# A change to a kernel

A Trainium2 kernel in Tile. Each change is traced through the code before it is run; then its result is given, and at the end why.

## The inputs

From the reference program:

~~~python
D_MODEL = 1024
BATCH = 1
SEQ = 1024
DEPTH = 1
MEM_LEN = 256
MIX_W = 512
N_BRANCH = 3
S5_GROUP_CH = 16
S5_GROUPS = MIX_W // S5_GROUP_CH
S5_STATE = 64
GLA_HEADS = 4
GLA_DK = 64
GLA_DV = 128
GLA_GATE_RANK = 16
GLA_TAU = 16.0
GLA_CHUNK = 64
ATT_GROUPS = ((128, 1), (512, 4), (2048, 16))
ATT_HEADS_PER_GROUP = 4
N_ATT_HEADS = ATT_HEADS_PER_GROUP * len(ATT_GROUPS)
ATT_HEAD_DIM = MIX_W // ATT_HEADS_PER_GROUP
ATT_BLOCK = 128
ALIBI_MAX_EXP = 8.0
X_HEADS = 4
X_HEAD_DIM = D_MODEL // X_HEADS
D_FF = 4 * D_MODEL
RMS_EPS = 1e-6
PROJ_WIDTHS = (MIX_W,
               GLA_HEADS * GLA_DK,
               GLA_HEADS * GLA_DK,
               GLA_HEADS * GLA_DV,
               GLA_GATE_RANK,
               GLA_HEADS * GLA_DV,
               N_ATT_HEADS * ATT_HEAD_DIM,
               N_ATT_HEADS * ATT_HEAD_DIM,
               N_ATT_HEADS * ATT_HEAD_DIM,
               N_BRANCH * D_MODEL)
D_IN = sum(PROJ_WIDTHS)
~~~

The reference program's inputs, by name, type and shape:

~~~text
x: float32 [1, 1024, 1024]
mem: float32 [1, 256, 1024]
g_mix: float32 [1, 1024]
w_in: float32 [1, 1024, 9744]
s5_a_re: float32 [1, 32, 64]
s5_a_im: float32 [1, 32, 64]
s5_log_step: float32 [1, 32]
s5_b_re: float32 [1, 32, 64, 16]
s5_b_im: float32 [1, 32, 64, 16]
s5_c_re: float32 [1, 32, 16, 64]
s5_c_im: float32 [1, 32, 16, 64]
s5_d: float32 [1, 512]
w_glu: float32 [1, 512, 512]
b_glu: float32 [1, 512]
w_gla_gate: float32 [1, 16, 256]
b_gla_gate: float32 [1, 256]
g_gla_out: float32 [1, 128]
w_branch: float32 [1, 3, 512, 1024]
w_out: float32 [1, 1024, 1024]
g_mem: float32 [1024]
g_cross: float32 [1, 1024]
w_xq: float32 [1, 1024, 1024]
w_xkv: float32 [1, 1024, 2048]
w_xo: float32 [1, 1024, 1024]
g_mlp: float32 [1, 1024]
w_up: float32 [1, 1024, 4096]
w_down: float32 [1, 4096, 1024]
g_final: float32 [1024]
~~~

## The kernel

This version passes the check below. Parts that the changes do not touch are left out, as marked.

~~~python
import math
from contextlib import ExitStack
import numpy as np
import concourse.bass as bass
import concourse.tile as tile
from concourse import mybir
F32 = mybir.dt.float32
F32R = mybir.dt.float32r
U8 = mybir.dt.uint8
AF = mybir.ActivationFunctionType
ALU = mybir.AluOpType
AX = mybir.AxisListType
PSUM = bass.MemoryType.PSUM
DRAM = bass.MemoryType.DRAM
P = 128
D = 1024
SEQ = 1024
NT = SEQ // P
KD = D // P
FF = 4096
MEM = 256
EPS = 1e-6
# ... lines 23 to 26 left out
NCH = SEQ // L5
# ... lines 28 to 30 left out
NI = 6
# ... lines 32 to 34 left out
OUT = (NT, P, KD, P)
NWAIT = 2
NSUB = 2
S5_SAVED = {"GTr": [4, 128], "GTi": [4, 128], "CLr": [576], "CLi": [576], "Tz": [8, 128], "ctab": [516], "stab": [516]}
# ... lines 39 to 45 stand in the diff
GLA_LV = (0, 2, 4, 6)
GLA_OUT = (0, 2, 4, 5, 7, 9)
GLA_O1 = 4
GLA_PER = 16
GATES_EARLY = [(1, j) for j in range(4)] + [(0, j) for j in range(4)] + [(2, 0)]
MARKS = []
class Sides:
    def __init__(self):
        self.live = []
    def add(self, gen, rate):
        s = [gen, rate, 0.0]
        self.live.append(s)
        return s
    def tick(self, w=1.0):
        for s in list(self.live):
            s[2] += s[1] * w
            while s[2] >= 1.0 and s in self.live:
                s[2] -= 1.0
                self._step(s)
    def _step(self, s):
        try:
            next(s[0])
        except StopIteration:
            self.live.remove(s)
    def finish(self, s):
        while s in self.live:
            self._step(s)
def body(tc, I, out, dbg=None, stop=None):
    nc = tc.nc
    PE, V, S, G, SP = nc.tensor, nc.vector, nc.scalar, nc.gpsimd, nc.sync
    es = ExitStack()
    uid = [0]
    def T(pool, shape, tag, dt=F32, bufs=None):
        uid[0] += 1
        return pool.tile(shape, dt, tag=tag, name=f"{tag}_{uid[0]}", bufs=bufs)
    def tap(name, ap):
        if dbg is not None and name in dbg:
# ... lines 83 to 89 left out
    cst = es.enter_context(pool("cst"))
    wp = es.enter_context(pool("wp"))
    slot = es.enter_context(pool("slot"))
    ev = es.enter_context(pool("ev"))
# ... lines 94 to 99 left out
    def qtile(shape):
        return T(pq, shape, "q")
    def tt(eng, o, a, b, op):
        return eng.tensor_tensor(out=o, in0=a, in1=b, op=op)
    def mul(o, a, b, eng=None):
        return tt(eng or V, o, a, b, ALU.mult)
    def add(o, a, b, eng=None):
        return tt(eng or V, o, a, b, ALU.add)
    def sub(o, a, b, eng=None):
        return tt(eng or V, o, a, b, ALU.subtract)
    def ts(o, a, s1, op0, s2=None, op1=None, eng=None):
        kw = {} if op1 is None else dict(op1=op1)
        return (eng or V).tensor_scalar(out=o, in0=a, scalar1=s1, scalar2=s2, op0=op0, **kw)
    def stt(o, a, s, b, op0, op1):
        return V.scalar_tensor_tensor(out=o, in0=a, scalar=s, in1=b, op0=op0, op1=op1)
    def act(o, a, f, **kw):
        return S.activation(o, a, f, **kw)
    def f(ap):
        return ap.bitcast(F32)
    def split(hi, lo, src, eng=None):
        S.copy(hi, src)
        sub(lo, src, f(hi), eng=eng)
    last = [""]
    def mark(nm):
        if dbg is not None:
            MARKS.append((nm, last[0]))
    def mm(o, l, r, start=True, stop=True):
        i = PE.matmul(o, l, r, start=start, stop=stop)
        last[0] = i.ins.name if hasattr(i, 'ins') else getattr(i, 'name', '')
    npool, close_n = open_pool("n0", side="right")
    xs = []
    def p0_x(t, q):
        x = T(npool, [P, KD, P], "x", bufs=4)
        q.dma_start(x, I["x"][t])
        xs.append(x)
    p0_x(0, SP)
    gv = T(cst, [P, 5, KD], "gv")
    G.dma_start(gv, I["c_g"])
# ... lines 138 to 146 stand in the diff
    V.memset(hsum, 0.0)
    V.memset(hsum[0:64, 0:1], 1.0)
    V.memset(hsum[64:128, 1:2], 1.0)
    def tr(o, a):
        n = a.shape[0]
        PE.transpose(o, a, ident[:n, :n])
    A_hi = T(slot, [P, KD * SEQ], "A_hi", F32R)
    A_lo = T(slot, [P, KD * SEQ], "A_lo", F32R)
    H = [a.rearrange("p (k n) -> p k n", k=KD) for a in (A_hi, A_lo)]
    H2 = [a.rearrange("p (h k n) -> p h k n", h=2, k=KD) for a in (A_hi, A_lo)]
    sides = Sides()
    state = {}
    blocks = []
    def plan(src):
        blocks.append(src if isinstance(src, list) else [src])
# ... lines 162 to 164 left out
    def win(c0, n=256):
        plan(kp(w_in[:, c0:c0 + n]))
# ... lines 167 to 190 left out
    for nm, nb in (("w_out", 4), ("w_xkv", 8), ("w_xq", 4), ("w_xo", 4)):
# ... lines 192 to 199 left out
    HB = 1056
    class Stream:
# ... lines 202 to 227 left out
        def begin(self, i):
# ... lines 229 to 232 left out
            hi = T(wp, [P, 2 * HB], "whi", F32R, bufs=2)
            lo = T(wp, [P, 2 * HB], "wlo", F32R, bufs=2)
# ... lines 235 to 238 left out
        def tick(self, eng=None):
            if self.todo:
                hi, lo, q, n = self.todo.pop(0)
                a = (q % 2) * n
                split(hi, lo, self.raw[0][:, a:a + n], eng)
                if q % 2:
                    self.raw.pop(0)
                    self.load()
        def next(self, ahead=True):
            i = self.i
            self.i += 1
            while self.todo:
                self.tick()
            if ahead:
                self.begin(i + 1)
            hi, lo, k, c = self.hl.pop(i)
            return [x[:, :k * c].rearrange("p (k c) -> p k c", k=k) for x in (hi, lo)]
    ws = Stream()
# ... lines 257 to 259 left out
    def defer(fn, n=1):
# ... lines 261 to 264 left out
    def spend(ns):
        clock[0] += ns
        while clock[0] >= TICK:
            clock[0] -= TICK
            clock[1] += 1
            while late and late[0][0] <= clock[1]:
                late.pop(0)[1]()
            if clock[1] % 2 == 0:
                ws.tick()
            sides.tick()
    def gemm(ps, lhs, rhs, K):
        for k in range(K):
# ... lines 277 to 279 left out
            for d in rh.shape[1:]:
                n *= d
            ns = max(107.0, n / 2.4)
            mm(ps, lh, rh, start=(k == 0), stop=False)
            mm(ps, lh, rl, start=False, stop=False)
            mm(ps, ll, rh, start=False, stop=(k == K - 1))
            if k < K - 1:
                spend(3 * ns)
        clock[0] += 3 * ns
    def both(fn):
        return lambda k: (fn(0, k), fn(1, k))
# ... lines 291 to 348 stand in the diff
    YB_d = [T(dr, [P, 4, SEQ], f"YB_d{x}", F32R) for x in range(2)]
    M1_d = T(dr, [KD, P, SEQ], "M1_d")
    s5_d = {n: [T(dr, [P] + w, f"{n}_d{q}") for q in range(4)] for n, w in S5_SAVED.items()}
    LR = T(gin, [P, NT, 16], "LR")
    def r_evac(j, t, ps):
# ... lines 354 to 364 stand in the diff
            o = (d0 + a) % P
            mul(rg[:, a:b], rg[:, a:b], gob[:, o:o + b - a], eng=G)
            a = b
        SP.dma_start(RG_d[:, t, d0:d0 + n], rg)
    rho = T(cst, [P, 16], "rho")
    def s5a(p, prm):
# ... lines 371 to 373 left out
        are, aim, lst, dD, i32, Br, Bi, Cr, Ci = prm
        yield
        D0 = T(p, [32, N, 16], "D0")
        mul(D0, dD.unsqueeze(2).to_broadcast([32, N, 16]), i32.unsqueeze(1).to_broadcast([32, N, 16]))
# ... lines 378 to 384 left out
        act(rho, er, AF.Exp, scale=8.0)
# ... lines 386 to 452 left out
        r2c, r2s, rc, rs = t_(), t_(), t_(), t_()
        V.tensor_copy(rc, cs)
        V.tensor_copy(rs, sn)
        for _ in range(3):
# ... lines 457 to 550 left out
    def late_loads():
# ... lines 552 to 558 left out
        SP.dma_start(s5prm[1], I["s5_a_im"])
        yield
        for x in range(2):
            SP.dma_start(s5prm[2][x * 64:(x + 1) * 64, :], I["s5_log_step"][x].partition_broadcast(64))
        yield
        SP.dma_start(s5prm[3], I["s5_d"])
        SP.dma_start(s5prm[4], I["c_id16"])
        yield
        for i, nm in enumerate(("s5_b_re", "s5_b_im", "s5_c_re", "s5_c_im")):
            SP.dma_start(s5prm[5 + i], I[nm])
# ... lines 569 to 571 left out
    for i in range(N_WARM):
        mm(wps[:, :P], ones, ones)
    def p1_gemm(t, j, i):
        w = w01[j]
        ps = mtile([P, 264])
        def lhs(k):
            for fn, x in plan1.get((i, k), []):
                fn(x)
# ... lines 580 to 597 stand in the diff
    next(lload)
    gemms = []
    for t in range(NT):
        gemms += [(t, j) for j in range(2 if t < NI else 1)]
    plan1 = {}
# ... lines 603 to 618 stand in the diff
        p1_gemm(t, j, i)
        if j == 0:
            next(lload, None)
    ws.begin(2)
    for _ in lload:
        pass
    V.tensor_copy(lmask, lm32)
    close_n()
    s5ap, close_s5a = open_pool("s5a", side="right")
    sd_s5a = sides.add(s5a(s5ap, s5prm), RATE["s5prep"])
    for t in range(NI, NT):
        for _ in range(4 // (NT - NI)):
            ws.tick()
        p1_gemm(t, 1, None)
    tap("hT_hi", f(A_hi))
    def fm(w, evac, rhs, nf=2, nh=2, K=KD, width=512, mid=None):
        for h in range(nh):
            for fi in range(nf):
                if h == 1 and fi == 0 and mid is not None:
                    mid()
                ps = mtile([P, width])
                gemm(ps, both(lambda x, k: w[x][:, k, fi * P:(fi + 1) * P]), both(lambda x, k: rhs(x, k, h)), K)
                evac(fi, h, ps)
    def fmH(w, evac):
        fm(w, evac, lambda x, k, h: H[x][:, k, h * 512:(h + 1) * 512])
    def tm(w, evac, lhs, n=256, K=KD, nt=NT, pre=None):
        for t in range(nt):
            if pre is not None:
                pre(t)
# ... lines 648 to 660 stand in the diff
            if qd > 3:
                return
            for n in names:
                two = n in ("Ut", "ctab", "stab")
                t = got[qd][n] = T(p, [P, 8, P] if n == "Ut" else [P] + S5_SAVED[n], n, bufs=2 if two else 1)
# ... lines 666 to 669 left out
        for _ in range(2):
            yield
        for qd in range(4):
            cur = got[qd]
# ... lines 674 to 676 left out
            for q in range(2):
                ps = qtile([P, 4, P])
# ... lines 679 to 681 left out
                cp(Ug[:, 4 * q:4 * q + 4, :], ps)
            yield
            SS = []
            for l in ("GTr", "GTi"):
                o = qtile([P, 4, P])
                for j in range(4):
                    for x in range(2):
                        mm(o[x * 64:(x + 1) * 64, j, :], cur[l][:, j, x * 64:(x + 1) * 64], Ug[:, 2 * j + x, :])
                SS.append(o)
                yield
            Sr, Si = SS
# ... lines 693 to 699 stand in the diff
            yield
            add(Vr, Vr, va, eng=G)
            mul(Vi, Si, c1)
            sub(Vi, Vi, vb)
            yield
            load(qd + 1, ("GTr", "GTi"))
            for v in (Vr, Vi):
                for j in range(4):
                    V.tensor_tensor_scan(out=v[:, j, :], data0=rho[:, j0 + j:j0 + j + 1].to_broadcast([P, NCH]),
                                         data1=v[:, j, :], initial=0.0, op0=ALU.mult, op1=ALU.add)
                yield
            load(qd + 1, ("ctab", "stab"))
            Xr, Xi = T(p, [P, 4, NCH], "Xr"), T(p, [P, 4, NCH], "Xi")
            m = NCH - 1
            c_, s_ = ctab[:, :, 1:NCH], stab[:, :, 1:NCH]
            G.memset(Xr[:, :, 0], 0.0)
            G.memset(Xi[:, :, 0], 0.0)
            mul(va[:, :, :m], Vi[:, :, :m], s_, eng=G)
            mul(vb[:, :, :m], Vi[:, :, :m], c_, eng=G)
# ... lines 719 to 740 left out
            for q in range(2):
# ... lines 742 to 744 left out
                hi, lo = (g_.rearrange("p (c t) -> p t c", t=L5)[:, 4 * q:4 * q + 4, :] for g_ in gh)
# ... lines 746 to 790 left out
    def gla(p, B, GQ, GK, GV):
# ... lines 792 to 795 left out
        def tpair(tp, base):
# ... lines 797 to 799 left out
            def at(tick, fn):
                ev_list.append((base + tick, len(ev_list), fn))
# ... lines 802 to 809 left out
            def e1():
                mul(s["Qe"], s["Qe"], q_)
                act(s["Ke"], s["Ke"], AF.Exp, scale=1.0 / 16)
            def e2():
# ... lines 814 to 816 left out
            def e3():
                s["dg"] = dg = qtile([P, 4, 2])
# ... lines 819 to 833 left out
            def level(li, Hh, l0):
                nb = 256 // (2 * Hh)
# ... lines 836 to 871 left out
            def outp(t, o0):
# ... lines 873 to 875 left out
                def oa():
# ... lines 877 to 882 left out
                    for hp in range(2):
                        for x in range(2):
                            h = 2 * hp + x
                            mm(pu[x * 64:(x + 1) * 64, hp, :], s["KeT"][:, t * 2 + hp, x * 64:(x + 1) * 64], GV[:, tg, h * P:(h + 1) * P])
                def ob():
                    rg = r["rg"] = T(p, [P, 512], "rg")
                    SP.dma_start(rg, RG_d[:, tg, :])
                    for hp in range(2):
                        for x in range(2):
                            o = slice(x * 64, (x + 1) * 64)
                            stt(St2[o, hp, x, :], St[o, hp, x, :], eEnd[o, hp, tg:tg + 1], r["pu"][o, hp, :], ALU.mult, ALU.add)
                    st = r["st"] = T(ev, [P, 8], "gst", bufs=2)
                    jk = T(ev, [P, 512], "e1", bufs=2)
                    for h in range(4):
                        act(jk[:, h * P:(h + 1) * P], r["po"][:, h, :], AF.Square, accum_out=st[:, h:h + 1])
                    rstd(st[:, 4:8], st[:, 0:4], P, 4)
                def oc():
                    o1 = r["o1"] = T(ev, [P, 4, P], "e2", bufs=2)
                    mul(o1, r["po"], r["st"][:, 4:8].unsqueeze(2).to_broadcast([P, 4, P]))
                def od():
                    o2 = r["o1"].rearrange("p h d -> p (h d)")
                    mul(o2, o2, r["rg"], eng=G)
                def oe():
                    pt = r["pt"] = qtile([P, 4, P])
# ... lines 907 to 914 stand in the diff
                for i, fn in enumerate((oa, ob, oc, od, oe, of)):
                    at(o0 + GLA_OUT[i], fn)
            o0 = GLA_L0 + GLA_SP * 6 + GLA_LV[3] + 1
            outp(0, o0)
# ... lines 919 to 923 left out
        for tick, _, fn in ev_list:
            while now < tick:
                now += 1
                yield
            fn()
# ... lines 929 to 952 stand in the diff
        fmH(ws.next(), gate_evac(n, j))
    mark("s5a_fin")
    sides.finish(sd_s5a)
    close_s5a()
    mark("v")
# ... lines 958 to 964 stand in the diff
        mark("gla_fin")
        close_gt()
        close_gin()
        ghp, state["close_gh"] = open_pool("gh")
        GH = state["GH"] = [T(ghp, [P, 4, SEQ], f"GH{x}", F32R) for x in range(2)]
        bgl = state["bgl"] = T(ghp, [P, 4], "bgl")
        s5p, close_s5 = open_pool("s5b")
        sd_p2[1] = RATE["s5b"]
        yield from s5b(s5p, GH)
# ... lines 974 to 976 left out
    sd_p2 = sides.add(p2(), 1.0)
    mark("gates")
    for n, j in GATES_EARLY[GV_AT:]:
        fmH(ws.next(), gate_evac(n, j))
    sides.finish(sd_p2)
    GH, bgl = (state[x] for x in ("GH", "bgl"))
    ypool, close_y = open_pool("yy")
    mark("glu")
    tap("GH_hi", f(GH[0]))
    YA = [T(ypool, [P, 4, SEQ], f"YA{x}", F32R) for x in range(2)]
    def glu_evac(fi, h, ps):
        sl = slice(h * 512, (h + 1) * 512)
        sg = T(ev, [P, 512], "e1", bufs=2)
        act(sg, ps, AF.Sigmoid, bias=bgl[:, fi:fi + 1])
        y = T(ev, [P, 512], "e2", bufs=2)
        add(y, f(GH[0][:, fi, sl]), f(GH[1][:, fi, sl]))
        mul(y, y, sg)
        defer(lambda: split(YA[0][:, fi, sl], YA[1][:, fi, sl], y))
    fm(ws.next(), glu_evac, lambda x, k, h: GH[x][:, k, h * 512:(h + 1) * 512], nf=4, K=4)
    tap("YA_hi", f(YA[0]))
    def yb_load():
        for k in range(4):
            for x in range(2):
                G.dma_start(GH[x][:, k, :], YB_d[x][:, k, :])
                yield
# ... lines 1002 to 1008 stand in the diff
        pre = {}
        def fetch(i):
            if i >= len(seq):
                return
            fi, h = seq[i]
# ... lines 1014 to 1020 stand in the diff
                m = src(fi, h)
            pre[i] = (lg, m)
        look = LOOK if src is None else 2
        w = ws.next()
        for i in range(look - 1):
            fetch(i)
        for i, (fi, h) in enumerate(seq):
            fetch(i + look - 1)
            lg, m = pre.pop(i)
            if sig is None:
                act(lg, lg, AF.Sigmoid)
            else:
                lg = sig(fi, h)
            ps = mtile([P, 512])
            gemm(ps, both(lambda x, k: w[x][:, k, fi * P:(fi + 1) * P]),
# ... lines 1036 to 1042 stand in the diff
            o = T(ev, [P, 512], "e2", bufs=2)
            mul(o, ps, lg)
            add(o, o, state["m0", fi, h], eng=G)
            SP.dma_start(M1_d[4 * j + fi, :, h * 512:(h + 1) * 512], o)
        return dst
    for j in range(2):
        branch(0, j, YA, None, dst0)
        if j == 0:
            sides.finish(sd_yb)
        branch(1, j, GH, None, dst1(j))
    close_y()
    state["close_gh"]()
    mark("att")
    o0pool, close_o0 = open_pool("o0", side="right")
    opool, close_o = open_pool("o12", side="right")
    apool, close_a = open_pool("att")
# ... lines 1059 to 1064 left out
    def att(ip, g, h, q, k, v, O, st):
# ... lines 1066 to 1073 left out
        def stA(h, b):
# ... lines 1075 to 1087 left out
            pr = T(apool, [P, 256], "pr", bufs=3)[:, :n]
            act(pr, nl, AF.Exp, scale=-1.0, bias=st[:, h, 0, b:b + 1], accum_out=st[:, h, 1, b:b + 1])
            res[h, b] = (pr, kc[0] // P, n // P)
        def stB(h, b):
            pr, kb, n = res[h, b]
# ... lines 1093 to 1122 left out
    def merge(ip, O):
        Lt = []
        for _ in range(MW):
# ... lines 1126 to 1139 left out
        for _ in range(MW):
# ... lines 1141 to 1166 left out
        for _ in range(MW):
# ... lines 1168 to 1178 left out
        for _ in range(MW):
# ... lines 1180 to 1197 left out
    QS = -(float(P) ** -0.5)
    def att_side(ip, g, h, q, k, v, O, Os, st):
        yield from att(ip, g, h, q, k, v, O, st)
# ... lines 1201 to 1205 left out
    for ip in range(2):
        Os_prev, Os = Os, []
        for g in range(3):
            d = DIL[g]
            st = T(apool, [P, 2, 2, 8], "st", bufs=2)
            def qk_block(h):
                bw = 256 if g < 2 else 128
                bias = T(apool, [P, bw], "bias", bufs=2)
                SP.dma_start(bias, I["c_bias"][g, 2 * ip + h, :, 0:bw])
# ... lines 1215 to 1230 stand in the diff
                if g == 0:
                    return H[x][:, kk, b * P:(b + 1) * P]
                if g == 1:
                    r, bb = b // 2, b % 2
                    return H[x][:, kk, bb * 512 + r:(bb + 1) * 512:4]
                return H[x][:, kk, b::8]
            qk = qk_block(0)
            if prev is not None:
                sides.finish(prev)
# ... lines 1240 to 1246 stand in the diff
            Os.append(O)
            if g == 0:
                O0s.append(O)
            prev = sides.add(att_side(ip, g, 0, qk[:, 0, :], qk[:, 1, :], v, O, None, st), RATE["att"])
            qk = qk_block(1)
            sides.finish(prev)
            prev = sides.add(att_side(ip, g, 1, qk[:, 0, :], qk[:, 1, :], v, O, list(Os), st), RATE["att"])
    mark("gates2")
    prev[1] = 1.2
    def load_x(X):
        for t in range(NT):
            S.dma_start(X[:, t], I["x"][t])
            yield
    def p4():
        while prev in sides.live:
            yield
        close_a()
        xp, state["close_x"] = open_pool("xp")
        state["X"] = X = T(xp, [P, NT, KD, P], "X")
        state["sd_x"] = sides.add(load_x(X), RATE["loadx"])
        yield from merge(1, Os)
# ... lines 1268 to 1270 left out
        YC = state["YC"] = [T(yp, [P, 4, SEQ], f"YC{x}", F32R) for x in range(2)]
# ... lines 1272 to 1284 left out
    YC, X, close_y, close_x = (state[x] for x in ("YC", "X", "close_y", "close_x"))
    tap("YC_hi", f(YC[0]))
    def m_src(j):
        def src(fi, h):
            m = T(ev, [P, 512], f"e{1 + fi % 2}", bufs=2)
            SP.dma_start(m, M1_d[4 * j + fi, :, h * 512:(h + 1) * 512])
            return m
        return src
    def dst2(j):
        def dst(fi, h, ps, lg, m):
            mul(lg, ps, lg)
            add(m, lg, m, eng=G)
            defer(lambda: split(H2[0][:, h, 4 * j + fi, :], H2[1][:, h, 4 * j + fi, :], m), DEF2)
        return dst
    for j in range(2):
        branch(2, j, YC, m_src(j), dst2(j))
    sides.finish(sd_mg)
    sides.finish(state["sd_x"])
    flush()
    tap("MG_hi", f(A_hi))
    close_y()
    mark("w_out")
    kvpool, close_kv = open_pool("kv")
    KT = [T(kvpool, [P, 4, MEM], f"kv{x}") for x in range(2)]
# ... lines 1309 to 1344 stand in the diff
                for fi in range(2):
                    if j == 0 and ready is not None:
# ... lines 1347 to 1399 stand in the diff
    OX = []
    SC = 1.0 / 16
    cross = {"done": 0}
    def cross_attention():
        units = [(p, h) for p in range(4) for h in range(4)]
# ... lines 1405 to 1410 stand in the diff
            t, c = n % 2, slice(n // 2 * 512, n // 2 * 512 + 512)
            split(*(x[:, t, c] for x in VS), VM[t][:, c])
        def qsplit(u):
            if u >= len(units):
                return
            p, h = units[u]
            t = T(kvpool, [P, 2, 2, MEM], f"kv{u % 3}", F32R)
            hi, lo = t[:, 0], t[:, 1]
            q = QX[p // 2][:, 2 * h:2 * h + 2, p % 2 * 256:(p % 2 + 1) * 256]
            (G if QS_POOL else S).tensor_copy(hi, q) if QS_POOL else S.copy(hi, q)
            sub(lo, q, f(hi), eng=G)
            qs[u] = (hi, lo)
        def cA(u):
            p, h = units[u]
            qh, ql = qs.pop(u)
            ps = qtile([P, 2, MEM])
            for t in range(2):
                for i in range(2):
                    a = slice(t * P, (t + 1) * P)
                    kh, kl = (x[:, 2 * h + i, :] for x in KS)
                    mm(ps[:, t, :], qh[:, i, a], kh, start=(i == 0), stop=False)
                    mm(ps[:, t, :], qh[:, i, a], kl, start=False, stop=False)
                    mm(ps[:, t, :], ql[:, i, a], kh, start=False, stop=(i == 1))
            sc[u] = ps
        def cS(u):
            ps = sc[u]
            st = T(ev, [P, 4, 2], "cst", bufs=4)
            V.tensor_reduce(out=st[:, 0, :], in_=ps, op=ALU.max, axis=AX.X)
            ts(st[:, 1, :], st[:, 0, :], -SC, ALU.mult)
# ... lines 1440 to 1446 stand in the diff
        def cS2(u):
            pr, st = pr_[u]
            V.reciprocal(st[:, 3, :], st[:, 2, :])
            for t in range(2):
                if PR_ACT:
                    act(pr[:, t, :], pr[:, t, :], AF.Copy, scale=st[:, 3, t:t + 1])
                else:
                    ts(pr[:, t, :], pr[:, t, :], st[:, 3, t:t + 1], ALU.mult)
        def cB(u):
            pr, _ = pr_.pop(u)
            ps = qtile([P, 2, 256])
            for i in range(2):
                for t in range(2):
                    tr(ps[:, i, t * P:(t + 1) * P], pr[:, t, i * P:(i + 1) * P])
            pt_[u] = [T(ev, [P, 2, 256], nm, F32R, bufs=n) for nm, n in (("e2", 2), ("e1", 2))]
            split(*pt_[u], ps)
        def cC(u):
            p, h = units[u]
            ph, pl = pt_.pop(u)
            po = qtile([P, 2, 256])
            for dd in range(2):
                for i in range(2):
                    vh, vl = (x[:, i, h * 256 + dd * P:h * 256 + (dd + 1) * P] for x in VS)
# ... lines 1470 to 1473 left out
        def cD(u):
# ... lines 1475 to 1477 left out
            if p < 2:
                o = [x[:, 1, k, p * 256:(p + 1) * 256] for x in H2]
            else:
                if h == 0:
                    OX.append(T(cpool, [P, 2, 8, 256], f"qx{p - 2}", F32R))
                o = [OX[p - 2][:, x, k, :] for x in range(2)]
            split(*o, po)
            if h == 3:
                cross["done"] = p + 1
# ... lines 1487 to 1494 left out
        yield
        qsplit(1)
        vsplit(1)
        yield
# ... lines 1499 to 1504 stand in the diff
        for n in range(len(units) + 4):
            stage(cD, n - 4)
            qsplit(n + 2)
            stage(cA, n)
# ... lines 1509 to 1512 left out
            stage(cS2, n - 1)
            yield
            stage(cC, n - 3)
            yield
# ... lines 1517 to 1523 stand in the diff
        cross["side"][1] = RATE["cross2"]
        while cross["done"] < (2, 3, 4)[pi]:
# ... lines 1526 to 1573 stand in the diff
        a_ = acts.pop(j)
        w = ws.next()
        for a, b in (THIRDS if last else HALVES):
            ss = []
            for d in range(KD):
                ps = qtile([P, b - a])
                gemm(ps, both(lambda x, k: w[x][:, k, d * P:(d + 1) * P]),
                     both(lambda x, k: a_[x][:, k, a:b]), 2)
                c = X[:, a // P:b // P, d, :]
                if not last:
# ... lines 1584 to 1598 stand in the diff
                else:
                    state["fin"] = sides.add(g, 0.6)
        if last:
            for s in list(sides.live):
                sides.finish(s)
# ... lines 1604 to 1613 left out
def _consts():
    i = np.arange(P)
    lm = np.zeros((P, 7, 64), np.float32)
    for li, h in enumerate(LEVELS):
        nb = 64 // h
        iq = (np.arange(nb)[:, None] * 2 * h + h + np.arange(h)[None, :]).reshape(-1)
# ... lines 1620 to 1637 left out
def _layout(inp):
    a = {k: np.asarray(v) for k, v in inp.items()}
    sq = {k: (v[0] if v.shape[0] == 1 else v) for k, v in a.items()}
    for k in ("s5_a_re", "s5_a_im"):
        sq[k] = sq[k].reshape(16, 128).T
    sq["s5_log_step"] = sq["s5_log_step"].reshape(16, 2).T
    for k in ("s5_b_re", "s5_b_im"):
        sq[k] = sq[k].reshape(16, 128, 16).transpose(1, 0, 2)
    for k in ("s5_c_re", "s5_c_im"):
        sq[k] = sq[k].reshape(16, 2, 16, 64).transpose(1, 3, 0, 2).reshape(128, 16, 16)
# ... lines 1648 to 1651 left out
        sq[k] = sq[k].reshape(-1, P, KD, P).transpose(0, 3, 2, 1)
# ... lines 1653 to 1668 left out
~~~

## The check

Each version is built for the chip and then run in the instruction-level simulator with its race detector on. The run must end, and the outputs must be finite and agree with the reference within bounds. A version can fail by a data race, a semaphore race, a deadlock, NaN or inf, wrong values, a read of memory that it has not written, or a refusal by the build. The simulator fills memory that was never written with NaN and refuses most reads of bytes that still belong to an earlier tile. Tile gives a tile its slot at its first write; tiles of one tag take their slots in the order in which the code first writes them, while other ready work may be reordered; a deadlock over slots is found when the kernel is built.

## Change 1, to the kernel above

~~~diff
--- before.py
+++ after.py
@@ -39,7 +39,7 @@
 MAGIC = 12582912.0
 PI2 = (6.28125, 0.0019350051879882812, 2 * math.pi - 6.28125 - 0.0019350051879882812)
 PI_IN = float(np.nextafter(np.float32(math.pi), np.float32(0)))
-RATE = {"s5prep": 0.5, "s5a": 0.9, "gprep": 0.7, "gla": 1.0, "s5b": 1.0, "att": 0.8, "merge": 0.7, "tail": 1.8, "loadx": 0.1, "cross": 2.0, "cross2": 2.0, "norm1": 0.8, "norm2": 1.8, "yb": 0.8}
+RATE = {"s5prep": 0.5, "s5a": 0.9, "gprep": 0.7, "gla": 1.0, "s5b": 1.0, "att": 0.8, "merge": 0.7, "tail": 1.8, "loadx": 0.1, "cross": 2.0, "cross2": 2.0, "norm1": 0.8, "norm2": 1.8, "roots": 1.0, "yb": 0.8}
 GLA_PRE = (0, 2, 4, 6, 8)
 GLA_L0 = 4
 GLA_SP = 2
@@ -138,9 +138,11 @@
     ident = T(cst, [P, P], "ident")
     S.dma_start(ident, I["c_ident"])
     lmask = T(cst, [P, 7 * 64], "lmask", U8)
-    mhalf = T(cst, [P, 8], "mhalf")
+    mhalf = T(cst, [P, 16], "mhalf")
     V.memset(mhalf, -0.5)
-    act(T(cst, [P, 8], "warm"), mhalf, AF.Sigmoid)
+    act(T(cst, [P, 16], "warm"), mhalf, AF.Sigmoid)
+    RSB = T(cst, [P, SEQ], "RSB")
+    RSC = T(cst, [P, 24], "RSC")
     ones = T(cst, [P, P], "ones")
     V.memset(ones, 1.0)
     hsum = T(cst, [P, 2], "hsum")
@@ -291,58 +293,64 @@
     def rstd(r, ss, n, width):
         ts(r, ss, 1.0 / n, ALU.mult, EPS, ALU.add, eng=G)
         tt(G, r, r, mhalf[:, :width], ALU.pow)
-    def root_a(ss):
-        n = ss[0].shape[1] // P
-        ps = qtile([P, 4])
-        for t in range(n):
-            for i, a in enumerate(ss):
-                mm(ps[:, t:t + 1], a[:, t * P:(t + 1) * P], ones[:, 0:1], start=(i == 0), stop=(i == len(ss) - 1))
-        r = T(ev, [P, 4], "rs4", bufs=3)[:, :n]
-        ts(r, ps[:, :n], EPS, ALU.add)
-        tt(G, r, r, mhalf[:, :n], ALU.pow)
-        return r
-    def diag(r, dg):
+    SCN = 1.0 / 32
+    def root_a(dst, cols):
+        ps = qtile([P, 16])[:, :len(cols)]
+        for i, a in enumerate(cols):
+            for n, c in enumerate(a if isinstance(a, list) else [a]):
+                mm(ps[:, i:i + 1], c, ones[:, 0:1], start=(n == 0), stop=(not isinstance(a, list) or n == len(a) - 1))
+        ts(dst, ps, EPS, ALU.add)
+        tt(G, dst, dst, mhalf[:, :len(cols)], ALU.pow)
+    def diag(r):
         n = r.shape[1]
+        dg = T(ev, [P, 512], "e1", bufs=2)[:, :n * P]
         mul(dg.rearrange("p (t n) -> p t n", n=P), ident.unsqueeze(1).to_broadcast([P, n, P]),
             r.unsqueeze(2).to_broadcast([P, n, P]))
         return dg
-    def root_b(dg):
+    def spread(dg):
         ps = qtile([P, dg.shape[1]])
         mm(ps, ones, dg)
         return ps
-    def tile_sq(p, x, g, n=1):
+    def by_g(x, g):
+        return g.unsqueeze(2).to_broadcast([P, x.shape[1], P])
+    def tile_sq(p, x, dst, n=1):
         sq = T(p, [P, KD, P], "sq", bufs=n)
-        act(sq, x, AF.Square, scale=1.0 / 32)
-        red = T(p, [P, P], "red", bufs=2)
-        V.tensor_reduce(out=red, in_=sq.rearrange("p k n -> p n k"), op=ALU.add, axis=AX.X)
-        mul(x, x, g.unsqueeze(2).to_broadcast([P, KD, P]), eng=G)
-        return red
-    def tile_scale(x, rs):
-        for q in range(2):
-            c = x[:, 4 * q:4 * q + 4, :]
-            mul(c, c, rs.unsqueeze(1).to_broadcast([P, 4, P]))
+        act(sq, x, AF.Square, scale=SCN)
+        V.tensor_reduce(out=dst, in_=sq.rearrange("p k n -> p n k"), op=ALU.add, axis=AX.X)
     def tile_split(dst, x, t):
         for q in range(2):
             k = slice(4 * q, 4 * q + 4)
             split(dst[0][:, k, t * P:(t + 1) * P], dst[1][:, k, t * P:(t + 1) * P], x[:, k, :])
+    alt = [0]
+    def cp(o, a):
+        alt[0] ^= 1
+        if alt[0]:
+            S.copy(o, a)
+        else:
+            V.tensor_copy(o, a)
+    def cps(o, a, c):
+        alt[0] ^= 1
+        if alt[0]:
+            act(o, a, AF.Copy, scale=c)
+        else:
+            ts(o, a, c, ALU.mult)
     gin, close_gin = open_pool("gin")
     gob = T(gin, [P, P], "gob")
     lm32 = T(npool, [P, 7 * 64], "lm32")
     wg = T(gin, [16, 256], "wg")
     bg = T(gin, [P, 2], "bg")
-    hs = {}
+    xg = {}
+    def p0_g(t):
+        xg[t] = T(npool, [P, KD, P], "xg", bufs=2)
+        for q in range(2):
+            k = slice(4 * q, 4 * q + 4)
+            mul(xg[t][:, k, :], xs[t][:, k, :], by_g(xs[t][:, k, :], gv[:, 0, k]), eng=G if t else V)
     def p0_a(t):
-        hs[t] = tile_sq(npool, xs[t], gv[:, 0], 2)
+        tile_sq(npool, xs[t], RSB[:, t * P:(t + 1) * P], 2)
     def p0_m(t):
-        hs[t] = root_a([hs[t]])
-    def p0_d(t):
-        hs[t] = diag(hs[t], T(npool, [P, P], "rs", bufs=2))
-    def p0_r(t):
-        hs[t] = root_b(hs[t])
-    def p0_s(t):
-        tile_scale(xs[t], hs.pop(t))
+        root_a(RSC[:, t:t + 1], [RSB[:, t * P:(t + 1) * P]])
     def p0_b(t):
-        tile_split(H, xs[t], t)
+        tile_split(H, xg.pop(t), t)
     RG_d = T(dr, [P, NT, 512], "RG_d")
     U_d = T(dr, [P, 32, L5, 16], "U_d")
     GT_d = T(dr, [3, KD, P, SEQ], "GT_d")
@@ -354,11 +362,11 @@
         c0, n = (16, 248) if j == 0 else (0, 264)
         d0 = 0 if j == 0 else 248
         if j == 0:
-            S.copy(LR[:, t, :], ps[:, 0:16])
+            ts(LR[:, t, :], ps[:, 0:16], RSC[:, t:t + 1], ALU.mult)
         sg = T(ev, [P, 512], "e1", bufs=2)[:, :n]
-        act(sg, ps[:, c0:c0 + n], AF.Sigmoid)
+        act(sg, ps[:, c0:c0 + n], AF.Sigmoid, scale=RSC[:, t:t + 1])
         rg = T(ev, [P, 512], "e2", bufs=2)[:, :n]
-        mul(rg, ps[:, c0:c0 + n], sg)
+        stt(rg, ps[:, c0:c0 + n], RSC[:, t:t + 1], sg, ALU.mult, ALU.mult)
         a = 0
         while a < n:
             b = min(n, a + P - (d0 + a) % P)
@@ -580,18 +588,13 @@
             return [h[:, k, t * P:(t + 1) * P] for h in H]
         gemm(ps, lhs, both(lambda x, k: w[x][:, k, :]), KD)
         r_evac(j, t, ps)
+    p0_g(0)
+    p0_b(0)
+    p0_x(3, SP)
+    for _ in range(4):
+        ws.tick()
     p0_a(0)
-    ws.tick()
-    p0_m(0)
-    ws.tick()
-    p0_d(0)
-    p0_r(0)
-    p0_s(0)
-    p0_x(3, SP)
-    p0_b(0)
-    ws.tick()
-    ws.tick()
-    p0_a(1)
+    p0_g(1)
     w01 = [ws.next()]
     ws.tick()
     ws.tick()
@@ -603,16 +606,15 @@
     def at(i, k, fn, t):
         plan1.setdefault((max(i, 0), k), []).append((fn, t))
     for t in range(NT):
-        c = min(gemms.index((t, 0)), 2 * NI) - (t > 2)
+        c = min(gemms.index((t, 0)), 2 * NI)
         if t > 1:
-            at(c - 4, 0, p0_a, t)
+            at(c - 4, 0, p0_g, t)
         if t > 0:
-            at(c - 3, 2, p0_m, t)
-            at(c - 2, 6, p0_d, t)
-            for fn in (p0_r, p0_s, p0_b):
-                at(c - 1, 0, fn, t)
+            at(c - 2, 6, p0_a, t)
+            at(c - 1, 0, p0_b, t)
+        at(c, 4, p0_m, t)
         if t + 4 < NT:
-            at(c - 1, 0, lambda x: p0_x(x, SP), t + 4)
+            at(c - 1, 6, lambda x: p0_x(x, SP), t + 4)
     for i, (t, j) in enumerate(gemms):
         if i == 1:
             w01.append(ws.next(ahead=False))
@@ -648,13 +650,6 @@
             ps = mtile([P, n])
             gemm(ps, both(lambda x, k: lhs(x, k, t)), both(lambda x, k: w[x][:, k, :]), K)
             evac(t, ps)
-    alt = [0]
-    def cp(o, a):
-        alt[0] ^= 1
-        if alt[0]:
-            S.copy(o, a)
-        else:
-            V.tensor_copy(o, a)
     def s5b(p, GH):
         got = [{} for _ in range(5)]
         def load(qd, names):
@@ -693,7 +688,7 @@
             ctab, stab = (cur[n].rearrange("p (a b) -> p a b", a=4) for n in ("ctab", "stab"))
             c1, s1 = ctab[:, :, 1:], stab[:, :, 1:]
             Vr, Vi = T(p, [P, 4, NCH], "Vr"), T(p, [P, 4, NCH], "Vi")
-            va, vb = T(p, [P, 4, NCH], "va"), T(p, [P, 4, NCH], "vb")
+            va, vb = T(ev, [P, 4, NCH], "e1", bufs=2), T(ev, [P, 4, NCH], "e2", bufs=2)
             mul(Vr, Sr, c1)
             mul(vb, Sr, s1)
             mul(va, Si, s1)
@@ -907,8 +902,8 @@
                     for h in range(4):
                         tr(pt[:, h, :], r["o1"][:, h, :])
                 def of():
-                    hi = T(p, [P, 4, P], "sp_hi", F32R)
-                    lo = T(p, [P, 4, P], "sp_lo", F32R)
+                    hi = T(ev, [P, 4, P], "e1", F32R, bufs=2)
+                    lo = T(ev, [P, 4, P], "e2", F32R, bufs=2)
                     split(hi, lo, r["pt"])
                     for x, y in enumerate((hi, lo)):
                         G.dma_start(YB_d[x][:, :, tg * P:(tg + 1) * P], y)
@@ -929,24 +924,47 @@
     def u_evac(j):
         ub = T(gin, [P, 16, L5, 16], "GK" if j else "GQ")
         def fn(s, ps):
-            cp(ub[:, :, s, :], ps.rearrange("p (g c) -> p g c", c=16))
+            cps(ub[:, :, s, :], ps.rearrange("p (g c) -> p g c", c=16), RSC[:, 16 + s:17 + s])
             if s == L5 - 1:
                 SP.dma_start(U_d[:, 16 * j:16 * (j + 1)], ub)
         return fn
     mark("u")
+    root_a(RSC[:, 8:24], [RSB[:, b % 2 * 512 + b // 2:(b % 2 + 1) * 512:4] for b in range(8)]
+           + [RSB[:, b::8] for b in range(8)])
+    def roots(pieces, got, need):
+        for pi, (a, b) in enumerate(pieces):
+            while got["in"] < need + pi:
+                yield
+            for _ in range(NWAIT if need else 1):
+                yield
+            if need:
+                r4 = T(ev, [P, 4], "rs4", bufs=3)[:, :(b - a) // P]
+                root_a(r4, [RSB[:, t:t + P] for t in range(a, b, P)])
+                yield
+            else:
+                r4 = RSC[:, a // P:b // P]
+            dg = diag(r4)
+            yield
+            ps = spread(dg)
+            yield
+            S.copy(RSB[:, a:b], ps)
+    HALVES = [(0, 512), (512, 1024)]
+    THIRDS = [(0, 512), (512, 768), (768, 1024)]
+    sd_r = sides.add(roots(HALVES, {"in": 9}, 0), 0.5)
     for j in range(2):
         tm(ws.next(), u_evac(j), lambda x, k, s: H[x][:, k, s::L5])
+    sides.finish(sd_r)
     mark("qk")
     GQ = T(gin, [P, 2, SEQ], "GQ")
     GK = T(gin, [P, 2, SEQ], "GK")
     GV = T(gin, [P, NT, 512], "GV")
     GB = T(gin, [P, 2, SEQ], "B")
-    fmH(ws.next(), lambda fi, h, ps: act(GQ[:, fi, h * 512:(h + 1) * 512], ps, AF.Copy, scale=0.125))
-    fmH(ws.next(), lambda fi, h, ps: S.copy(GK[:, fi, h * 512:(h + 1) * 512], ps))
+    fmH(ws.next(), lambda fi, h, ps: stt(GQ[:, fi, h * 512:(h + 1) * 512], ps, 0.125, RSB[:, h * 512:(h + 1) * 512], ALU.mult, ALU.mult))
+    fmH(ws.next(), lambda fi, h, ps: mul(GK[:, fi, h * 512:(h + 1) * 512], ps, RSB[:, h * 512:(h + 1) * 512]))
     def gate_evac(n, j):
         def fn(fi, h, ps):
-            o = T(ev, [P, 512], "e3", bufs=3)
-            cp(o, ps)
+            o = T(ev, [P, 512], "e3", bufs=2)
+            mul(o, ps, RSB[:, h * 512:(h + 1) * 512])
             SP.dma_start(GT_d[n, 2 * j + fi, :, h * 512:(h + 1) * 512], o)
         return fn
     for n, j in GATES_EARLY[:GV_AT]:
@@ -958,7 +976,7 @@
     gtp, close_gt = open_pool("gtmp", side="right")
     sd_gla = [sides.add(gla_prep(gtp, GB), RATE["gprep"])] + [sides.add(gla(gtp, GB, GQ, GK, GV), RATE["gla"])]
     for j in range(2):
-        tm(ws.next(), lambda t, ps: cp(GV[:, t, 256 * j:256 * (j + 1)], ps), lambda x, k, t: H[x][:, k, t * P:(t + 1) * P])
+        tm(ws.next(), lambda t, ps: cps(GV[:, t, 256 * j:256 * (j + 1)], ps, RSC[:, t:t + 1]), lambda x, k, t: H[x][:, k, t * P:(t + 1) * P])
     def p2():
         while any(x in sides.live for x in sd_gla):
             yield
@@ -1002,7 +1020,7 @@
     sd_yb = sides.add(yb_load(), RATE["yb"])
     tap("YB_hi", f(GH[0]))
     mark("br01")
-    LOOK = 3
+    LOOK = 2
     def branch(n, j, Y, src, dst, sig=None):
         flush()
         seq = [(fi, h) for h in range(2) for fi in range(4)]
@@ -1014,7 +1032,7 @@
             sl = slice(h * 512, (h + 1) * 512)
             lg = None
             if sig is None:
-                lg = T(ev, [P, 512], "e3", bufs=3)
+                lg = T(ev, [P, 512], "e3", bufs=2)
                 SP.dma_start(lg, GT_d[n, 4 * j + fi, :, sl])
             m = None
             if src is not None:
@@ -1036,7 +1054,7 @@
                  both(lambda x, k: Y[x][:, k, h * 512:(h + 1) * 512]), 4)
             dst(fi, h, ps, lg, m)
     def dst0(fi, h, ps, lg, m):
-        m0 = state["m0", fi, h] = T(ypool, [P, 512], "m0", bufs=8)
+        m0 = state["m0", fi, h] = T(ypool, [P, 512], "m0", bufs=6) if h or fi > 1 else T(ev, [P, 512], "e1", bufs=2)
         mul(m0, ps, lg)
     def dst1(j):
         def dst(fi, h, ps, lg, m):
@@ -1215,16 +1233,17 @@
                 biases.append(bias)
                 qk = T(apool, [P, 2, SEQ], "qk", bufs=2)
                 def fn(fi, h, ps):
+                    rb = RSB[:, h * 512:(h + 1) * 512]
                     if d == 1:
                         o, i_ = qk[:, fi, h * 512:(h + 1) * 512], ps
                     else:
                         m = 512 // d
                         o = qk[:, fi, :].rearrange("p (r m) -> p r m", r=d)[:, :, h * m:(h + 1) * m]
-                        i_ = ps.rearrange("p (m r) -> p r m", r=d)
+                        i_, rb = (x.rearrange("p (m r) -> p r m", r=d) for x in (ps, rb))
                     if fi:
-                        cp(o, i_)
+                        mul(o, i_, rb)
                     else:
-                        act(o, i_, AF.Copy, scale=QS)
+                        stt(o, i_, QS, rb, ALU.mult, ALU.mult)
                 fmH(ws.next(), fn)
                 return qk
             def vl(x, kk, b):
@@ -1240,7 +1259,7 @@
                 if g == 0:
                     sd_mg = sides.add(merge(ip - 1, Os_prev), RATE["merge"])
             v = T(apool, [P, NT, 256], "av")
-            tm(ws.next(), lambda b, ps: cp(v[:, b, :], ps), vl)
+            tm(ws.next(), lambda b, ps: cps(v[:, b, :], ps, RSC[:, (0, 8, 16)[g] + b:(0, 8, 16)[g] + b + 1]), vl)
             if sd_mg is not None and g > 0:
                 sides.finish(sd_mg)
             O = T(o0pool if g == 0 else opool, [P, 2, SEQ], f"O{g}", bufs=2 if g == 0 else 1)
@@ -1309,36 +1328,38 @@
     VM = [T(kvpool, [P, D], f"kv{2 + x}") for x in range(2)]
     mpool, close_m = open_pool("mem")
     MT = [T(mpool, [P, KD, MEM], f"MT{x}", F32R) for x in range(2)]
+    SSM = T(mpool, [P, MEM], "SSM")
+    RSM = T(mpool, [P, MEM], "RSM")
+    RCM = T(mpool, [P, 2], "RCM")
     def mem_norm():
         for t in range(2):
             x = T(mpool, [P, KD, P], "x")
             G.dma_start(x, I["mem"][t])
             yield
-            red = tile_sq(mpool, x, gv[:, 1])
-            yield
-            rs = root_a([red])
-            yield
-            yield
-            rs = root_b(diag(rs, red))
-            yield
-            tile_scale(x, rs)
+            tile_sq(mpool, x, SSM[:, t * P:(t + 1) * P])
+            yield
+            mul(x, x, by_g(x, gv[:, 1]), eng=G)
             yield
             tile_split(MT, x, t)
             yield
+        root_a(RCM, [SSM[:, t * P:(t + 1) * P] for t in range(2)])
+        yield
+        dg = diag(RCM)
+        yield
+        S.copy(RSM, spread(dg))
     sd_mem = sides.add(mem_norm(), 0.2)
-    SCN = 1.0 / 32
     def tn(ap):
         return ap.rearrange("p (t n) -> p t n", n=P)
-    def residual(a, b, d, ps, SS):
+    def residual(a, b, d, ps):
         c = X[:, a // P:b // P, d, :]
         add(c, c, tn(ps))
         if d == 0:
-            act(tn(SS[:, a:b]), c, AF.Square, scale=SCN)
+            act(tn(RSB[:, a:b]), c, AF.Square, scale=SCN)
             return
-        q = T(ev, [P, 512], "e3", bufs=3)[:, :b - a]
+        q = T(ev, [P, 512], "e3", bufs=2)[:, :b - a]
         act(tn(q), c, AF.Square, scale=SCN)
-        add(SS[:, a:b], SS[:, a:b], q, eng=G)
-    def res_gemm(nb, pieces, rhs, SS, last, ready=None):
+        add(RSB[:, a:b], RSB[:, a:b], q, eng=G)
+    def res_gemm(nb, pieces, rhs, last, ready=None):
         for j in range(nb):
             w = ws.next()
             for pi, (a, b) in enumerate(pieces):
@@ -1347,53 +1368,36 @@
                         ready(pi, fi)
                     ps = mtile([P, b - a])
                     gemm(ps, both(lambda x, k: w[x][:, k, fi * P:(fi + 1) * P]), both(lambda x, k: rhs(x, k, pi)), KD)
-                    residual(a, b, 2 * j + fi, ps, SS)
-                if j == nb - 1:
-                    last(pi)
-    def norms(pieces, SS, RS, g, got):
-        for pi, (a, b) in enumerate(pieces):
-            while got["in"] <= pi:
+                    residual(a, b, 2 * j + fi, ps)
+                last(j - nb + 1, pi)
+    def xsplit(g, got, need):
+        for h in range(2):
+            for d in range(KD):
+                while got["in"] < need(h, d):
+                    yield
+                c = X[:, 4 * h:4 * h + 4, d, :]
+                hi, lo = (tn(x[:, h, d, :]) for x in H2)
+                act(hi, c, AF.Copy, scale=g[:, d:d + 1])
+                stt(lo, c, g[:, d:d + 1], f(hi), ALU.mult, ALU.subtract)
                 yield
-            for _ in range(NWAIT):
-                yield
-            rs = root_a([SS[:, a:b]])
-            yield
-            yield
-            rs = diag(rs, SS[:, a:b])
-            yield
-            rs = root_b(rs)
-            yield
-            S.copy(RS[:, a:b], rs)
-            for d in range(KD):
-                h = T(ev, [P, 512], f"e{1 + d % 2}", bufs=2)[:, :b - a]
-                stt(tn(h), X[:, a // P:b // P, d, :], g[:, d:d + 1], tn(RS[:, a:b]), ALU.mult, ALU.mult)
-                o = slice(a % 512, a % 512 + b - a)
-                hi, lo = (x[:, a // 512, d, o] for x in H2)
-                S.copy(hi, h)
-                sub(lo, h, f(hi), eng=G if d % NSUB else V)
-                yield
-            got["out"] = pi + 1
-    HALVES = [(0, 512), (512, 1024)]
-    THIRDS = [(0, 512), (512, 768), (768, 1024)]
-    def got_piece(got):
-        def fn(pi):
-            got["in"] = pi + 1
-        return fn
-    SS1 = T(mpool, [P, SEQ], "SS")
-    RS1 = T(mpool, [P, SEQ], "RS")
+            got["out"] = h + 1
     got1 = {"in": 0, "out": 0}
-    sd_n = sides.add(norms(HALVES, SS1, RS1, gv[:, 2], got1), RATE["norm1"])
-    res_gemm(4, HALVES, lambda x, k, pi: H2[x][:, pi, k, :], SS1, got_piece(got1))
+    sd_n1 = [sides.add(roots(HALVES, got1, 1), RATE["roots"]), sides.add(xsplit(gv[:, 2], got1, lambda h, d: h + 1), RATE["norm1"])]
+    def last_w_out(j, pi):
+        if j == 0:
+            got1["in"] = pi + 1
+    res_gemm(4, HALVES, lambda x, k, pi: H2[x][:, pi, k, :], last_w_out)
     sides.finish(sd_mem)
     mark("norm1")
     mark("xkv")
     for j in range(4):
-        fm(ws.next(), lambda fi, h, ps: cp(KT[j // 2][:, 2 * (j % 2) + fi, :], ps), lambda x, k, h: MT[x][:, k, :], nh=1, width=MEM)
+        fm(ws.next(), lambda fi, h, ps: mul(KT[j // 2][:, 2 * (j % 2) + fi, :], ps, RSM), lambda x, k, h: MT[x][:, k, :], nh=1, width=MEM)
     for j in range(4):
-        tm(ws.next(), lambda t, ps: cp(VM[t][:, 256 * j:256 * (j + 1)], ps),
+        tm(ws.next(), lambda t, ps: cps(VM[t][:, 256 * j:256 * (j + 1)], ps, RCM[:, t:t + 1]),
            lambda x, k, t: MT[x][:, k, t * P:(t + 1) * P], nt=2)
     close_m()
-    sides.finish(sd_n)
+    for x in sd_n1:
+        sides.finish(x)
     mark("xq")
     cpool, close_c = open_pool("crs")
     QX = [T(cpool, [P, 8, 512], f"qx{x}") for x in range(2)]
@@ -1405,6 +1409,7 @@
         KS = [a[:, :8 * MEM].rearrange("p (k m) -> p k m", k=8) for a in (A_hi, A_lo)]
         VS = [a[:, 8 * MEM:16 * MEM].rearrange("p (t d) -> p t d", t=2) for a in (A_hi, A_lo)]
         qs, sc, pr_, pt_, po_ = {}, {}, {}, {}, {}
+        prs = None
         def ksplit(h):
             split(*(x[:, 2 * h:2 * h + 2, :] for x in KS), KT[h // 2][:, 2 * (h % 2):2 * (h % 2) + 2, :])
         def vsplit(n):
@@ -1440,7 +1445,7 @@
             sc[u] = ps, st
         def cE(u):
             ps, st = sc.pop(u)
-            pr = T(ev, [P, 2, MEM], "e3", bufs=3)
+            pr = T(ev, [P, 2, MEM], "e3", bufs=2) if u % 3 == 2 else prs[:, u % 3]
             for t in range(2):
                 act(pr[:, t, :], ps[:, t, :], AF.Exp, scale=SC, bias=st[:, 1, t:t + 1], accum_out=st[:, 2, t:t + 1])
             pr_[u] = pr, st
@@ -1499,6 +1504,7 @@
         vsplit(2)
         vsplit(3)
         yield
+        prs = T(kvpool, [P, 2, 2, MEM], "kv3")
         def stage(fn, u):
             if 0 <= u < len(units):
                 fn(u)
@@ -1517,7 +1523,7 @@
     def begin_cross():
         cross["side"] = sides.add(cross_attention(), RATE["cross"])
     for j in range(4):
-        fm(ws.next(), lambda fi, h, ps: cp(QX[h][:, 2 * j + fi, :], ps),
+        fm(ws.next(), lambda fi, h, ps: mul(QX[h][:, 2 * j + fi, :], ps, RSB[:, h * 512:(h + 1) * 512]),
            lambda x, k, h: H2[x][:, h, k, :], mid=begin_cross if j == 3 else None)
     mark("cross")
     def ready(pi, fi):
@@ -1526,48 +1532,49 @@
             sides._step(cross["side"])
         if pi == 0 and fi == 0:
             mark("xo")
-    ready(0, 0)
-    SS2 = T(kvpool, [P, SEQ], "kv3")
     got2 = {"in": 0, "out": 0}
-    def last_xo(pi):
-        if pi == 0:
-            state["sd_n2"] = sides.add(norms(THIRDS, SS2, T(kvpool, [P, SEQ], "kv0"), gv[:, 3], got2), RATE["norm2"])
-        got2["in"] = pi + 1
-    res_gemm(4, THIRDS, lambda x, k, pi: OX[pi - 1][:, x, k, :] if pi else H2[x][:, 1, k, :], SS2, last_xo, ready)
+    sd_n2 = []
+    def last_xo(j, pi):
+        if j == -1 and pi == 2:
+            sd_n2.append(sides.add(xsplit(gv[:, 3], got2, lambda h, d: (0 if d < 6 else 1, 1 if d < 6 else 3)[h]), RATE["norm2"]))
+            sd_n2.append(sides.add(roots(THIRDS, got2, 1), RATE["roots"]))
+        if j == 0:
+            got2["in"] = pi + 1
+    res_gemm(4, THIRDS, lambda x, k, pi: OX[pi - 1][:, x, k, :] if pi else H2[x][:, 1, k, :], last_xo, ready)
     close_c()
     fpool, close_f = open_pool("ffn")
-    sd_n2 = state["sd_n2"]
     while got2["out"] < 1:
-        sides._step(sd_n2)
+        sides._step(sd_n2[0])
     mark("mlp")
     acts = {}
     def up(j):
         a = [T(fpool, [P, 2, SEQ], f"ac{x}", F32R, bufs=2) for x in range(2)]
         def evac(fi, h, ps):
-            r = T(ev, [P, 512], "e1", bufs=2)
-            act(r, ps, AF.Relu)
-            mul(r, r, r)
+            r = T(ev, [P, 512], "e2", bufs=2)
+            stt(r, ps, 0.0, RSB[:, h * 512:(h + 1) * 512], ALU.max, ALU.mult)
+            act(r, r, AF.Square)
             sl = slice(h * 512, (h + 1) * 512)
             defer(lambda: split(a[0][:, fi, sl], a[1][:, fi, sl], r))
         fm(ws.next(), evac, lambda x, k, h: H2[x][:, h, k, :],
-           mid=(lambda: sides.finish(sd_n2)) if j == 0 else None)
+           mid=(lambda: [sides.finish(x) for x in sd_n2]) if j == 0 else None)
         acts[j] = a
-    SS3 = T(kvpool, [P, SEQ], "kv1")
-    RS3 = T(kvpool, [P, SEQ], "kv2")
     def store(t, q, n, eng):
         k = slice(q, q + n)
         eng.dma_start(out[t][:, k, :], X[:, t, k, :])
     def fin(a, b, ss, quick):
-        r4 = root_a(ss)
-        yield
-        yield
-        ps = root_b(diag(r4, RS3[:, a:b]))
+        r4 = T(ev, [P, 4], "rs4", bufs=3)[:, :(b - a) // P]
+        root_a(r4, [[x[:, t:t + P] for x in ss] for t in range(0, b - a, P)])
+        yield
+        yield
+        dg = diag(r4)
+        yield
+        ps = spread(dg)
         yield
         for t in range(a // P, b // P):
             rs = ps[:, t * P - a:(t + 1) * P - a]
             for q in range(0, KD, 4):
-                w = [P, 4, P]
-                mul(X[:, t, q:q + 4, :], X[:, t, q:q + 4, :], rs.unsqueeze(1).to_broadcast(w), eng=V)
+                c = X[:, t, q:q + 4, :]
+                mul(c, c, rs.unsqueeze(1).to_broadcast([P, 4, P]))
                 store(t, q, 4, (SP, S)[q // 4] if quick else SP)
                 yield
     def down(j, last):
@@ -1584,15 +1591,15 @@
                     add(c, c, tn(ps))
                     continue
                 add(c, c, tn(ps))
-                q = T(ev, [P, 512], "e3", bufs=3)[:, :b - a]
+                q = T(ev, [P, 512], "e3", bufs=2)[:, :b - a]
                 if d == 0:
-                    q = SS3[:, a:b]
+                    q = RSB[:, a:b]
                 act(tn(q), c, AF.Square, scale=SCN)
                 if 0 < d < KD - 1:
-                    add(SS3[:, a:b], SS3[:, a:b], q, eng=G)
+                    add(RSB[:, a:b], RSB[:, a:b], q, eng=G)
                 ts(c, c, gv[:, 4, d:d + 1], ALU.mult)
             if last:
-                g = fin(a, b, [SS3[:, a:b], q], b == SEQ)
+                g = fin(a, b, [RSB[:, a:b], q], b == SEQ)
                 if b == SEQ:
                     for _ in g:
                         pass
~~~

### Trace

1. Hunks in order.
 - Constants: RATE gains "roots". `mhalf` and "warm" go to 16 columns. `RSB` [P,1024] and `RSC` [P,24] enter `cst`.
 - Norm helpers: `root_a(dst, cols)` uses a q tile [P,16]. `diag` takes tag e1. `spread`, `by_g` and `cps` are new. `xg` (2 slots) enters `npool`.
 - `r_evac`: scales by `RSC[:, t]`.
 - Phase 1: new places for `p0_g`, `p0_a`, `p0_b`, `p0_m`, `p0_x`.
 - s5b `va`/`vb` and gla `hi`/`lo` move to e1/e2.
 - Evacuations of u, q, k, v and the gates multiply by RSB or RSC.
 - e3 goes from 3 to 2 slots, LOOK to 2, and m0 splits into 6 `ypool` slots plus 2 e1.
 - Memory norm: SSM, RSM, RCM.
 - `norms` becomes `roots` + `xsplit`. `prs` takes tag kv3. MLP evac, `fin` and `down` use RSB.

2. Phase 1 schedule. `gemms` has 14 entries. (t,0) sits at 2t for t<6, then 12 and 13; the cap makes c=12 for both t=6 and t=7. First trip: `p0_g(0)`, `p0_b(0)`, `p0_a(0)` are explicit and `p0_m(0)` runs at (0,4), before `r_evac` of gemm 0 reads `RSC[:,0:1]`. Middle, t=3: g at (2,0), a at (4,6), b at (5,0), m at (6,4), and `r_evac` follows gemm 6. Last, t=7: b at (11,0), m at (12,4), and gemm 13 reads it. Every column is written first.

3. Are the x tiles alive? `xs[4]` takes x0's slot at (0,6), after `p0_g(0)` and `p0_a(0)`. For t=3, `p0_x(7)` is at (5,6), after a(3) at (4,6). g(7) at (8,0) finds `xs[7]` appended.

4. Does `xg` with 2 slots suffice? Steady state: g(t+2) at 2t follows b(t) at 2t-1. At the end g(6) and g(7) both stand at (8,0) while b(5) is at (9,0), so three tiles are written before the first reader in the text. xg7's GpSimd write waits for xg5's release. `p0_b(5)` is `S.copy` plus a Vector `sub`, and needs xg5 and H bytes only, nothing that follows xg7. Other ready work may be scheduled past the waiting write, so this is a delay with no cycle.

5. `root_a` flags: a bare AP gives start and stop both true. A list gives start at n=0 and stop at the last, and `len(a)` is evaluated only for lists. Columns share a bank, but each group closes before the next start clears the bits. Sixteen columns fit `mhalf` and the q tile.

6. Token orders. `u_evac` partition p holds token s+8p. `RSC[:,16+s]` comes from `RSB[:, b::8]` with b=s. For g=1, `vl` uses bb=b%2, r=b//2, step 4; the cols list uses `b % 2 * 512 + b // 2`, the same order, at offset 8. g=2 uses offset 16. They agree.

7. RSB changes meaning from sums to roots. The strided `root_a` is traced before `roots` is added, and `sides.finish(sd_r)` precedes the GQ evac. `diag`: column t*128+n holds r4[n,t] on partition n; a ones matmul copies it to all partitions. The moving operand is 512 wide, one bank. Residual overwrites RSB from w_out on, after the printed gate and q/k reads. Gate blocks (2,1) to (2,3) lie in left-out lines.

8. Operand legality. `stt(GQ…, ps, 0.125, RSB…)`, `mul(KT…, ps, RSM)` and the MLP `stt(r, ps, 0.0, RSB…)` each have one PSUM and one SBUF tensor, on Vector. The Trainium skill's PSUM page allows at most one PSUM tensor input there. GpSimd's new work touches SBUF only. `act` with a [P,1] scale is permitted by the ScalarE page.

9. MLP arithmetic: max(ps,0)*rs, squared, equals relu(rs*ps)² since rs>0. `xsplit`: hi=c*g rounded, lo=c*g-hi. Its scale is applied later for QX, and memory K and V use RSM and RCM. Each use of the unscaled operand in print has a scale.

10. `xsplit` on norm2 starts after j=2, pi=2, so d 0..5 of X are final. It writes H2 half 0, where KS and VS lived. `ready` at j=0, pi=2 forces `cross["done"]`=4, so the last cC is already traced. xo reads half 1 only in piece 0; half 1 is written once in≥1, after j=3 piece 0. d 6 and 7 wait for in≥1 and in≥3. Closed by `need`.

11. Is RSB[:, 0:512] a root when the first `up(0)` evac reads it? Only `sd_n2[0]` (xsplit) is stepped before "mlp"; `roots` is finished by `mid`, at h=1. After in=1 it needs six steps: two waits, root, diag, spread, copy. Until the first evac come four 256-wide gemms (about 2.56 µs each) and one 512-wide (about 5.1 µs), roughly 15 µs. At rate 1.0, TICK must be below about 2.5 µs. TICK's value is left out. Raw sums there would give wrong values, so this is the riskiest ordering.

12. Slots. m0: (0,0) and (1,0) take both e1 slots, the other six take `ypool`, and no other e1 writer is printed in branches 0 and 1; j=1's tiles wait on releases in branch 1. LOOK 2 keeps two `lg` live in two e3 slots. `prs` is written after `vsplit(3)`, the last printed read of VM[1]; 4096 bytes fit. Slice reuse is every third unit; the cE and cB positions are left out, but cC(u) at n=u+3 comes after cB(u), which the old three slots also bounded.

13. `down`: q of d=7 holds an e3 slot until `fin`'s first step. A later q may wait, but the other e3 slot is freed by the GpSimd `add` that reads q, and down's q-tag banks by `add(c, c, tn(ps))`, so `root_a` can get its bank. gla: o1 is read at +7, lo is taken at +9, and the next o1 at +8, two e2 slots. s5b's `va` is held across yields while the main line uses e3 only; later s5b lines are left out.

14. Space. Phase 1 grows about 8 KiB (xg +8, RSB +4, red and rs -2, e3 -2). Attention grows about 2 KiB, while s5b and gla give back 4 each. The total cannot be formed from printed lines.

15. Weighing. No certain fault appears. The riskiest new access is the first MLP evac's read of RSB, covered by pacing rather than by a finish; the roughly 15 µs of ticks against six steps probably closes it. Next come unseen space and e1 use in s5b. The forecast is a pass.

Verdict before the run: it passes the check (chance of passing: 72 in 100).

### Result

The version deadlocked.

~~~text
DeadlockException: Deadlock detected!
Tile xg_114_555 (needed by I-556, InstTensorTensor from kernel.py::103) is waiting for a slot of tag 'xg' of pool 'n0' (bufs=2); all of that tag's slots are held by xg_104_470, xg_113_552.
If the tiles on a line above must be live at the same time, raise bufs= for their tag or give some of them another tag.
  line 1672, in kernel: with tile.TileContext(nc) as tc:
~~~

## Trying a fix

The message: `xg_114` finds both `xg` slots held by `xg_104` and `xg_113`. Counting tiles back through gemms 6 to 8 makes these tokens 7, 5 and 6. The cap gives c=12 for t=6 and t=7, so `at(c - 4, 0, p0_g, t)` writes both at (8,0), while xg5's only reader, `p0_b(5)`, stands at (9,0). Step 4 saw this and called it a delay. The likely closing edge is engine order: `p0_m(4)` at (8,4) ends in a GpSimd `pow` behind xg7's GpSimd `mul`; gemm 8's `r_evac` needs that root on Scalar and Vector, ahead of `p0_b(5)`'s `split` there. A repair must write xg7 after `p0_b(5)` and before `p0_b(7)` at (11,0). Moving token 7 alone to (10,0) costs no third 4 KiB slot.

~~~diff
--- before.py
+++ after.py
@@ -609,5 +609,5 @@
         c = min(gemms.index((t, 0)), 2 * NI)
         if t > 1:
-            at(c - 4, 0, p0_g, t)
+            at(c - 4 + 2 * (t == NT - 1), 0, p0_g, t)
         if t > 0:
             at(c - 2, 6, p0_a, t)
~~~

With g(7) at (10,0), xg5's reader at (9,0) precedes it and xg6 holds the other slot, so each new `xg` write finds its older tile's reader already traced. `xs[7]` is loaded from (5,6), and `p0_b(7)` still follows at (11,0). No space is added. What remains is what this deadlock may have hidden: s5b's unprinted uses of e1 and e2, and the pacing of RSB before the first `up(0)` evac. A pass is somewhat likelier than not. Chance of passing: 66 in 100.

The patched version passed the check.

The run confirms that moving `p0_g(7)` to (10,0) removes the slot deadlock, and it shows no second fault; the patched version was not run on a chip. The engine-order edge stays unproven. "A repair must write xg7 after `p0_b(5)`" is too strong, since a third slot would also free the write. The patch cures the fault for the check and gives up two gemms of token 7's lead over its split.

## Why change 1 failed

The rule that decides the case is about slots: a tile's first write takes a slot, and a slot is freed only after the last use of its holder. That the stop comes while the kernel is built follows from the check's own description. Where no other slot of the tag comes free, a reader placed later in the code is safe only if it does not itself wait, directly or through other work, for the blocked write. The build shows that here the reader was not reached; which dependency held it back is inferred, not reported.

Before the change no `xg` existed. Each x tile was scaled in place, in a tag of four slots, and split from there into H. The two-slot `red` tag met the same clamp, with `p0_a` for t = 6 and t = 7 both at (7,0). But the reader of t = 5, `p0_m`, stood at (6,2), ahead of both. In the new schedule the reader is the split itself, at (9,0), behind the clamped write.

On a chip. The build stops while the instructions are being ordered, so no program exists and nothing reaches a chip.

The trace in hindsight. Step 4 is the wrong one. It found the place, then closed with "this is a delay with no cycle". It assumed that the scheduler would carry `tile_split` of t = 5 past the waiting `mul(xg[t][:, k, :], ...)`, on the ground that the split needs only xg5 and H bytes. That other ready work may be reordered does not promise this.

The printed code gave the warning: `bufs=2`, two `p0_g` calls in one list at (8,0), and readers at (9,0) and (11,0). Every other xg write in phase 1 has at most one unread tile before it, so the capped t = 7 was the only exception. Step 2 gave c = 12 for t = 7 and checked only that its RSC column was written in time.

Step 11 called the MLP's RSB read the riskiest access. The patched version keeps that pacing and passed.

To carry over. When a schedule table is edited for a tag with few slots, list each tile's first write and last read in code order, the clamped last trips included. If a write finds every slot held by a tile whose reader comes later in the code, treat it as a probable build deadlock and do not count on reordering to free the slot.
